# A change to a kernel

A Trainium2 kernel in raw Bass. Each change is traced through the code before it is run; then its result is given, and at the end why.

## The inputs

From the reference program:

~~~python
D_MODEL = 1024
BATCH = 1
SEQ = 512
DEPTH = 2
DEC_BATCH = 8
DEC_SEQ = 16
PAST_LEN = 256
CHUNK = 64
D_PLE = 256
D_FF = 2816
N_EVEN = (DEPTH + 1) // 2
N_ODD = DEPTH // 2
H_A = 4
DK_A = 128
DV_A = 128
CONV_A = 4
QKV_A = H_A * (2 * DK_A + DV_A)
H_B = 4
DK_B = 128
DV_B = 128
CONV_C = 3
MIX_EVEN = H_A * DV_A + H_B * DV_B
EPS = 1e-6
kernel_name = "hybrid_gdn_mlstm_shortconv_stream_step"
_drawn_inputs = setup_inputs
def setup_inputs(seed: int = 0) -> dict:
    key = jax.random.key(seed)
    ks = jax.random.split(key, 32)
    nrm = lambda k, s, sc: jax.random.normal(k, s, jnp.float32) * sc
    dt = jnp.exp(jax.random.uniform(ks[20], (N_EVEN, H_A), jnp.float32, np.log(1e-3), np.log(1e-1)))
    return {
        "x_prompt": nrm(ks[0], (BATCH, SEQ, D_MODEL), 1.0),
        "x_sample": nrm(ks[1], (DEC_BATCH, DEC_SEQ, D_MODEL), 1.0),
        "state_gdn_conv": nrm(ks[2], (N_EVEN, DEC_BATCH, CONV_A - 1, QKV_A), 1.0),
        "state_gdn_S": nrm(ks[3], (N_EVEN, DEC_BATCH, H_A, DK_A, DV_A), 0.1),
        "state_mlstm_C": nrm(ks[4], (N_EVEN, DEC_BATCH, H_B, DK_B, DV_B), 0.1),
        "state_mlstm_n": nrm(ks[5], (N_EVEN, DEC_BATCH, H_B, DK_B), 0.1),
        "state_mlstm_m": nrm(ks[6], (N_EVEN, DEC_BATCH, H_B), 1.0),
        "state_conv": nrm(ks[7], (N_ODD, DEC_BATCH, CONV_C - 1, D_MODEL), 1.0),
        "p_prompt": nrm(ks[8], (DEPTH, BATCH, SEQ, D_PLE), 1.0),
        "p_sample": nrm(ks[9], (DEPTH, DEC_BATCH, DEC_SEQ, D_PLE), 1.0),
        "norm_g": 1.0 + nrm(ks[10], (DEPTH, 4, D_MODEL), 0.02),
        "final_norm": 1.0 + nrm(ks[11], (D_MODEL,), 0.02),
        "ffn_w_gu": nrm(ks[12], (DEPTH, 2, D_MODEL, 2 * D_FF), D_MODEL ** -0.5),
        "ffn_w_d": nrm(ks[13], (DEPTH, 2, D_FF, D_MODEL), D_FF ** -0.5),
        "w_ple": nrm(ks[14], (DEPTH, D_PLE, D_MODEL), D_PLE ** -0.5),
        "w_ple_gate": nrm(ks[15], (DEPTH, D_MODEL, D_MODEL), D_MODEL ** -0.5),
        "w_in_even": nrm(ks[16], (N_EVEN, D_MODEL, sum(_even_split_sizes())), D_MODEL ** -0.5),
        "gdn_conv_w": nrm(ks[17], (N_EVEN, CONV_A, QKV_A), CONV_A ** -0.5),
        "gdn_a_log": jnp.log(jax.random.uniform(ks[18], (N_EVEN, H_A), jnp.float32, 1.0, 16.0)),
        "gdn_dt_bias": dt + jnp.log(-jnp.expm1(-dt)),
        "gdn_norm_w": 1.0 + nrm(ks[19], (N_EVEN, DV_A), 0.02),
        "mlstm_b_i": nrm(ks[21], (N_EVEN, H_B), 0.1),
        "mlstm_b_f": jnp.linspace(3.0, 6.0, H_B, dtype=jnp.float32)[None, :] + nrm(ks[22], (N_EVEN, H_B), 0.1),
        "mlstm_norm_w": 1.0 + nrm(ks[23], (N_EVEN, H_B * DV_B), 0.02),
        "w_out_even": nrm(ks[24], (N_EVEN, MIX_EVEN, D_MODEL), MIX_EVEN ** -0.5),
        "w_in_odd": nrm(ks[25], (N_ODD, D_MODEL, 3 * D_MODEL), D_MODEL ** -0.5),
        "conv_c_w": nrm(ks[26], (N_ODD, CONV_C, D_MODEL), CONV_C ** -0.5),
        "w_out_odd": nrm(ks[27], (N_ODD, D_MODEL, D_MODEL), D_MODEL ** -0.5),
    }
def setup_inputs(seed=0):
    import zlib
    import numpy as np
    out = dict(_drawn_inputs(seed))
    spreads = {}
    factors = {'final_norm': 2.824, 'gdn_norm_w': 6.08, 'mlstm_b_i': 4.322, 'mlstm_norm_w': 6.622}
    for name, (base, spread) in spreads.items():
        noise = np.random.default_rng([zlib.crc32(name.encode()), seed]).standard_normal(out[name].shape)
        drawn = base * np.exp(spread * noise) if base else spread * noise
        out[name] = __import__('jax').numpy.asarray(drawn.astype(out[name].dtype))
    for name, factor in factors.items():
        out[name] = (out[name] * factor).astype(out[name].dtype)
    return out
~~~

## The kernel

This version passes the check below. Parts that the changes do not touch are left out, as marked.

~~~python
import concourse.bass as bass
from concourse import mybir
from contextlib import ExitStack
def stream_step(nc, ins, outs):
    fp32 = mybir.dt.float32
    fp32r = mybir.dt.float32r
    ALU = mybir.AluOpType
    ACT = mybir.ActivationFunctionType
    P = 128
    BATCH, SEQ, D = ins["x_prompt"].shape
    DECB, DECT, _ = ins["x_sample"].shape
    DEPTH = ins["norm_g"].shape[0]
    DFF = ins["ffn_w_d"].shape[2]
    DPLE = ins["w_ple"].shape[1]
    HA, DK = ins["state_gdn_S"].shape[2:4]
# ... lines 16 to 32 left out
    with ctx:
# ... lines 34 to 152 left out
        def heads(i):
            return bank(i).rearrange("p (h t) -> p h t", h=HA)
# ... lines 155 to 162 left out
        def VS(i):
            return VS8[:, i, :].rearrange("p (h t) -> p h t", h=HA)
# ... lines 165 to 181 left out
        def W(i):
            return W9[:, i, 0:HA * P].rearrange("p (h t) -> p h t", h=HA)
# ... lines 184 to 241 left out
        o_summed = sem("o_summed")
        o_root = sem("o_root")
        o_inverse = sem("o_inverse")
        o_broad = sem("o_broad")
        o_used = sem("o_used")
        o_gated = sem("o_gated")
        o_high = sem("o_high")
        v_spread = sem("v_spread")
        c_product = sem("c_product")
        num_done = sem("num_done")
        u_first = sem("u_first")
        o_kept = sem("o_kept")
        gcol_kept = sem("gcol_kept")
        c_added = sem("c_added")
        s_added = sem("s_added")
        p_kept = sem("p_kept")
        n_moved = sem("n_moved")
        c_loaded = sem("c_loaded")
        m_final = sem("m_final")
        y_in = sem("y_in")
        y_copied = sem("y_copied")
        col_root = sem("col_root")
        y_dve = sem("y_dve")
        y_act = sem("y_act")
        ident_ready = sem("ident_ready")
        core = {k: sem("core_" + k) for k in (
            "bcast",
            "prod", "expin", "c0", "x0", "xt0",
            "gam", "eg",
            "kk", "np", "tr", "ktr",
            "kend", "ctl", "x6", "xr",
            "m1", "d2", "d", "ks",
            "m1c", "rtok", "utok",
            "rT", "rt", "u", "o",
            "uexp", "sup", "up")}
        Z_M1 = {1: 12, 2: 2, 3: 2, 4: 5, 5: 4, 6: 3}
        Z_D = {1: 0, 2: 2, 3: 2, 4: 2, 5: 2, 6: 4}
        ml_pe, ml_act, ml_dve = sem("ml_pe"), sem("ml_act"), sem("ml_dve")
        ML_PE = "gates qin qk floor vt kin kt num den up0 up1".split()
        ML_ACT = "gates qin floor vt kin kt den".split()
        ML_DVE = "gates qk q out up0 up1".split()
# ... lines 283 to 289 stand in the diff
        jobs = []
        block_job = []
        units = []
        pair_job = []
        pair_src = []
        def job(kind, n=None):
            jobs.append((kind, n))
            return len(jobs) - 1
        def blk(src, kt, kind):
            blocks.append((src, kt))
            block_job.append(job(kind, len(blocks) - 1))
            units.append(("block", len(blocks) - 1))
            return len(blocks) - 1
        def pair_blk(w, col):
            pair_src.append((w, col))
            pair_job.append((job("pair"), job("pair")))
            units.append(("pair", len(pair_src) - 1))
            return len(pair_src) - 1
        stages = []
        prod = 0
        def side(p):
            return [(xh, xl), (hh, hl)][p // 4]
        def other(p):
            return [(hh, hl), (xh, xl)][p // 4]
        def load_stage():
            nonlocal prod
            s = dict(kind="load", vec=job("vec"), x=[job("xT") for _ in range(KD)], cs=job("cs"), prod=0, tau=0)
            stages.append(s)
            prod = 1
        def ffn_stage(i, f, first_pair):
            nonlocal prod
            gu, dn = ins["ffn_w_gu"][i, f], ins["ffn_w_d"][i, f]
            j0 = 0
            for part, cnt in enumerate(PARTS):
                s = dict(kind="gu", count=cnt, norm=None, prod=prod - 1, first=part == 0, tau=ntau - 1, side=side(prod - 1))
                if part == 0:
                    s["g0"] = blk((gu, 0), KD, "gate")
                    if prod > 1:
# ... lines 328 to 340 left out
                s = dict(kind="down", n0=len(blocks), kt=cnt, last=last, scale=-0.5, hbase=first_pair + j0, layer=i, tau=None, hid=other(prod - 1),
# ... lines 342 to 370 left out
        s["gates"] = blk((None, 0), KD, "gates")
# ... lines 372 to 384 left out
        stages.append(dict(kind="down", n0=len(blocks), kt=KD, last=True, scale=1.0, hbase=pairs, prod=prod, g=2 * KD, tau=ntau, stored=16, split=True, hid=other(prod - 1)))
# ... lines 386 to 436 left out
        stages.append(dict(kind="down", n0=len(blocks), kt=KD, last=True, scale=1.0, hbase=pairs, prod=prod, g=6 * KD, tau=ntau, stored=18, hid=other(prod - 1)))
# ... lines 438 to 483 left out
        for kind, n in units:
# ... lines 485 to 495 left out
            for g, group in enumerate(slots):
                uses = [last_use[c] for c in group if last_use[c] is not None]
                hi_user[kind, n, g] = [(k, max(v for k_, v in uses if k_ == k)) for k in sorted({k for k, _ in uses})]
                for c in group:
                    last_use[c] = ("pair", 7 * n + ORDER.index(c) + 1) if kind == "pair" else ("block", done_at(block_job[n]))
# ... lines 501 to 514 left out
        def next_unit(n, by):
            at_ = units.index(("block", n)) + by
# ... lines 517 to 540 left out
        def _(sp):
# ... lines 542 to 557 left out
            def source(n):
                src, kt = blocks[n]
                if len(src) == 2:
                    return src[0].rearrange("(k p) c -> p k c", p=P)[:, :, src[1]:src[1] + P]
                return src[0][src[2]:src[2] + kt * P, src[1]:src[1] + P].rearrange("(k p) c -> p k c", p=P)
# ... lines 563 to 582 left out
            for s in stages:
# ... lines 584 to 589 left out
                elif s["kind"] in ("down", "ple", "odd_in", "even_in"):
                    count = {"down": KD, "ple": 2 * KD, "odd_in": 3 * KD, "even_in": 2 * NA + 1}[s["kind"]]
                    for n in range(max(ahead, s["n0"]), s["n0"] + count):
# ... lines 593 to 597 left out
                        if "p_layer" in s and n == s["n0"] + 3:
                            sp.wait_ge(prod_done, 7 * len([p for p in units[:units.index(("block", n))] if p[0] == "pair"]))
# ... lines 600 to 648 left out
        def _(pool):
# ... lines 650 to 679 left out
            def low(n, kt):
                slot = raw_pos["block", n]
                pool.wait_ge(hi_ready, n + 1)
                pool.tensor_tensor(ring(wlo, n), raw[:, slot, 0:kt, :], ring(whi, n).bitcast(fp32),
                                   ALU.subtract).then_inc(lo_ready, 1)
            n = 0
            while n < NB:
                kt = blocks[n][1]
# ... lines 688 to 695 left out
                low(n, kt)
                n += 1
        @block.tensor
        def _(pe):
# ... lines 700 to 705 left out
            def mm(n, hi, lo, first=None, part=None):
                j, kt = block_job[n], blocks[n][1]
                wh, wl = ring(whi, n), ring(wlo, n)
                k0, k1 = part or (0, kt)
# ... lines 710 to 712 left out
                for k in range(k0, k1):
# ... lines 714 to 719 left out
                    for c in range(2):
                        cs = slice(c * HT, (c + 1) * HT)
                        last = pe.matmul(ps[j % 4][:, c, 0:HT], wl[:, k], hi[:, k, cs], start=False, stop=(k == kt - 1))
                if k1 == kt:
# ... lines 724 to 811 left out
            def delta_tile(s, filled, t):
# ... lines 813 to 823 left out
                mlstm_part(t, "gates")
# ... lines 825 to 828 left out
                for l in range(1, L):
# ... lines 830 to 843 left out
                    for part in {1: ["qin"], 2: ["floor"], 3: ["kin"], 4: ["kt"], 5: ["den"], 6: ["up0"]}[l]:
# ... lines 845 to 852 left out
                    for part in {1: ["qk"], 2: ["vt"], 4: ["num"]}.get(l, []):
# ... lines 854 to 862 left out
                last.then_inc(core["rt"], 1)
                z_fill(s, filled, 6)
                pe.wait_ge(core["rtok"], t + 1)
# ... lines 866 to 880 left out
            def o_spread(q):
                out = ps[3] if q < HA else ps[1 + q % 2]
                pe.wait_ge(o_inverse, 1 + q // HA)
                if q == 0:
                    pe.wait_ge(ms_dve, MS_DVE.index("out") + 1)
# ... lines 886 to 889 left out
                else:
                    pe.wait_ge(o_used, q - 1)
                for c in range(2):
                    for off, w, row in norm_chunks(q, c):
                        last = pe.matmul(out[:, c, off:off + w], ident[0:6 * HA, row:row + 1].to_broadcast([6 * HA, P]), rrow[:, q // HA, 0:w],
                                         start=True, stop=True)
                last.then_inc(o_broad, 1)
            def sample_tile():
                t, w = NTILE - 1, DECT
                L = LVLS
                q, k = qkv[:, 0:HA, tile(t)], qkv[:, HA:2 * HA, tile(t)]
                li, l2 = (LVL - 1) * t, (LVL - 2) * t
                pe.wait_ge(core["prod"], t + 1)
                per_head(4, lambda h: k[:, h], lambda h: W(0)[:, h]).then_inc(core["kk"], 1)
                pe.wait_ge(z_out, 4 * t)
                per_head(5, lambda h: k[:, h], lambda h: q[:, h]).then_inc(core["np"], 1)
                pe.wait_ge(o_kept, 1)
                for h in range(HA):
                    last = pe.transpose(bank(2)[:, h * P:(h + 1) * P], k[:, h], ident[:])
                last.then_inc(core["ktr"], 1)
                pe.wait_ge(core["c0"], t + 1)
                for h in range(HA):
                    last = pe.transpose(bank(4)[:, h * P:(h + 1) * P], W(7)[:, h], ident[:])
                last.then_inc(core["tr"], 1)
                for l in range(1, L):
                    pe.wait_ge(core["ctl"], li + l)
                    if l == 1:
                        pe.wait_ge(core["x0"], t + 1)
                    else:
                        pe.wait_ge(core["x6"], l2 + l - 1)
                    per_head(0, lambda h: W(1)[:, h], lambda h: W(6)[:, h]).then_inc(core["m1"], 1)
                    if l == 1:
                        pe.wait_ge(core["xt0"], t + 1)
                    else:
                        sample_part({2: "gates", 3: "qin"}[l])
                    pe.wait_ge(core["m1c"], li + l)
                    if l > 1:
                        pe.wait_ge(core["xr"], li + l - 1)
# ... lines 928 to 936 stand in the diff
                    for b in range(DECB):
# ... lines 938 to 948 stand in the diff
                per_head(4, lambda h: W(7)[:, h], lambda h: W(8)[:, h]).then_inc(core["u"], 1)
                sample_part("kt")
                sample_num(1)
                pe.wait_ge(core["utok"], t + 1)
                per_head(0, lambda h: W(1)[:, h], lambda h: W(5)[:, h]).then_inc(core["o"], 1)
                state_c(0)
                sample_num(2)
                sample_num(3)
                sample_part("den")
                state_c(1)
                sample_part("nsum")
                o_sums(0)
                state_s(0)
                state_c(2)
                o_spread(0)
                state_s(1)
                o_spread(1)
                state_c(3)
                o_spread(2)
                state_s(2)
                o_spread(3)
                o_sums(HA)
                state_s(3)
                o_spread(4)
            def first_blocks(s):
                n, (hi, lo) = s["n0"], s["hid"]
                pe.wait_ge(o_used, HA)
                mm(n, hi, lo, first=(h_ready, s["hbase"]), part=(0, HA))
                o_spread(5)
                pe.wait_ge(ms_dve, MS_DVE.index("n") + 1)
                pe.wait_ge(o_root, 2)
                pe.transpose(bank(0)[0:HB, P:2 * P], pC[:, :, P], ident[:])
                for h in range(HB):
                    last = pe.transpose(bank(1)[0:DECB, h * P:(h + 1) * P], stc[:, h, :, P], ident[:])
                last.then_inc(n_moved, 1)
                o_spread(6)
                pe.wait_ge(states_done, 2)
                mm(n + 1, hi, lo, part=(0, HA))
# ... lines 987 to 990 left out
            def state_c(h):
                pe.wait_ge(v_spread, h + 1)
                if h == 0:
                    pe.wait_ge(p_kept, 1)
                    pe.wait_ge(ms_act, MS_ACT.index("kt") + 1)
                else:
                    pe.wait_ge(c_added, h)
                for c in range(2):
                    last = pe.matmul(ps[1][:, c, :], VS(6)[:, h], spread_v(h)[:, c * 4:(c + 1) * 4, :], start=True, stop=True)
                last.then_inc(c_product, 1)
            def state_s(h):
                if h == 0:
                    pe.wait_ge(u_first, 1)
                    pe.wait_ge(ms_dve, MS_DVE.index("n") + 1)
# ... lines 1005 to 1010 left out
            def sample_num(h):
# ... lines 1012 to 1014 left out
                if h == 0:
                    pe.wait_ge(ms_act, MS_ACT.index("vt") + 1)
                    pe.wait_ge(ms_dve, MS_DVE.index("q") + 1)
                pe.matmul(bank(7)[:, hs:hs + P], VS(5)[:, h], VS(3)[:, h], start=True, stop=False)
# ... lines 1019 to 1022 left out
            def sample_part(part):
                t = NTILE - 1
                q, k, v = (qkv[:, a:a + HB, tile(t)] for a in (8, 12, 20))
                if part == "gates":
                    pe.wait_ge(ml_dve, ml(ML_DVE, t - 1, "up1"))
                    spread(6, R2, 0, t)
                    last = pe.transpose(bank(7)[:, 0:P], R1[:, tile(t)], ident[:])
                elif part in ("qin", "floor", "kend"):
                    if part == "qin":
                        pe.wait_ge(gcol_kept, 1)
                    else:
                        pe.wait_ge(ms_act, MS_ACT.index("qin" if part == "floor" else "floor") + 1)
                    last = spread(7, R2, {"qin": 32, "floor": 64, "kend": 96}[part], t)
                elif part == "qk":
                    pe.wait_ge(ms_dve, MS_DVE.index("gates") + 1)
                    last = per_head(6, lambda h: k[:, h], lambda h: q[:, h])
                elif part == "vt":
                    pe.wait_ge(ms_dve, MS_DVE.index("qk") + 1)
                    for h in range(HB):
                        last = pe.transpose(bank(6)[:, h * P:(h + 1) * P], v[:, h], ident[:])
                elif part == "kt":
                    pe.wait_ge(ms_dve, MS_DVE.index("kend") + 1)
                    for h in range(HB):
                        last = pe.transpose(bank(6)[:, h * P:(h + 1) * P], VS(4)[:, h], ident[:])
                elif part == "den":
                    pe.wait_ge(ms_act, MS_ACT.index("kt") + 1)
                    pe.wait_ge(ms_dve, MS_DVE.index("nq") + 1)
                    for h in range(HB):
                        hs = h * P
                        pe.matmul(bank(6)[:, hs:hs + P], one[:].to_broadcast([P, P]), VS(3)[:, h], start=True, stop=False)
                        last = pe.matmul(bank(6)[:, hs:hs + P], one[:].to_broadcast([P, P]), VS(7)[:, h], start=False, stop=True)
                else:
                    pe.wait_ge(z_out, 4 * (NTILE - 1))
                    for h in range(HB):
                        last = pe.matmul(bank(5)[:, h * DECB:(h + 1) * DECB], VS(6)[:, h], bmask[:], start=True, stop=True)
                last.then_inc(ms_pe, 1)
            def mlstm_part(t, part):
# ... lines 1060 to 1065 left out
                if part == "gates":
# ... lines 1067 to 1070 left out
                elif part in ("qin", "floor", "kin"):
                    if part == "qin":
                        pe.wait_ge(ml_dve, ml(ML_DVE, t, "gates"))
                    else:
                        pe.wait_ge(ml_act, ml(ML_ACT, t, "qin" if part == "floor" else "floor"))
                    if part == "kin":
                        last = pe.transpose(bank(7)[:, 0:P], R2[:, tile(t)], ident[:])
                    else:
                        last = spread(7, R2, {"qin": 32, "floor": 64}[part], t)
                elif part == "qk":
                    last = per_head(6, lambda h: k[:, h], lambda h: q[:, h])
                elif part == "vt":
                    pe.wait_ge(ml_dve, ml(ML_DVE, t, "qk"))
                    for h in range(HB):
                        last = pe.transpose(bank(6)[:, h * P:(h + 1) * P], v[:, h], ident[:])
                elif part == "kt":
                    pe.wait_ge(ml_act, ml(ML_ACT, t, "vt"))
# ... lines 1088 to 1095 left out
                elif part == "den":
                    pe.wait_ge(ml_act, ml(ML_ACT, t, "kt"))
# ... lines 1098 to 1101 left out
                elif part == "up0":
                    pe.wait_ge(ml_act, ml(ML_ACT, t, "den"))
# ... lines 1104 to 1109 left out
            for s in stages:
# ... lines 1111 to 1132 left out
                elif kind == "down":
                    if s.get("split"):
                        first_blocks(s)
                    for o in range(2 if s.get("split") else 0, KD):
# ... lines 1137 to 1197 left out
        def _(act):
# ... lines 1199 to 1205 left out
            def prep(n):
                kt = blocks[n][1]
                act.wait_ge(raw_loaded[raw_pos["block", n]], 16 * raw_need["block", n])
                free_ring(("block", n, 0))
                if blocks[n][0][0] is None:
                    act.wait_ge(in_loaded[4], 2 * 16)
                    act.copy(ring(whi, n).rearrange("p k (q c) -> p k q c", q=4)[:, :, :, 0:4],
                             wg[:].rearrange("p k (q c) -> p k q c", q=4)).then_inc(hi_ready, 1)
                else:
                    act.copy(ring(whi, n), raw[:, raw_pos["block", n], 0:kt, :]).then_inc(hi_ready, 1)
            def prep_pair(p, g):
# ... lines 1217 to 1221 left out
                act.copy(group_ring(whi, g), group_raw(p, g)).then_inc(pair_hi, 1)
# ... lines 1223 to 1235 left out
            def x_back(t, j, g):
# ... lines 1237 to 1239 left out
                act.activation(xg_back[:, i % 2], x[:, j, HT:T], ACT.Copy, scale=vec1[:, g + j:g + j + 1]).then_inc(back_ready, 1)
            def tau_round(t, i):
                act.wait_ge(tau_ready, KH * t + i + 1)
                act.copy(tau_hi[:, i], tau_row[:, i]).then_inc(tau_high, 1)
            def x_high(p, j, g):
                act.activation(side(p)[0][:, j, :], x[:, j, :], ACT.Copy, scale=vec1[:, g + j:g + j + 1]).then_inc(xg_hi, 1)
            def produce(p, j, g, ready=x_new, last=False):
# ... lines 1247 to 1254 left out
                elif g is None:
                    act.activation(yg[:, j, :], x[:, j, :], ACT.Copy, scale=vec1[:, DEPTH * 4 * KD + j:DEPTH * 4 * KD + j + 1]).then_inc(y_in, 1)
            def y_copy(s, q):
                j = s["y"][q]
                act.wait_ge(job_done, done_at(j))
                own(act.copy(ystage[:, 0:4, q * P:(q + 1) * P], ps[j % 4][:, 0, :].rearrange("p (t c) -> p t c", c=P)).then_inc(act_own, 1), act_own)
                own(act.copy(ystage[:, 4, q * P:(q + 1) * P], ps[j % 4][:, 1, 0:P]).then_inc(y_copied, 1), y_copied)
                act.sem_inc(slot_free[j % 4], 1)
            def norm_root(s):
                j = s["norm"]
                act.wait_ge(job_done, done_at(j))
                own(act.activation(halves(r[:]), ps[j % 4][:, :, 0:HT], ACT.Sqrt, scale=1.0 / D, bias=eps[:]).then_inc(root_ready, 1), root_ready)
# ... lines 1267 to 1271 left out
            def head_root(s, q, j, scale):
# ... lines 1273 to 1275 left out
                own(act.activation(halves(root[:]), ps[j % 4][:, :, 0:HT], ACT.Sqrt, scale=scale, bias=eps[:]).then_inc(hn_root, 1), hn_root)
                act.sem_inc(slot_free[j % 4], 1)
            def mlstm_part(t, part):
                if part == "gates":
                    act.wait_ge(ml_dve, ml(ML_DVE, t, "gates"))
                else:
                    act.wait_ge(ml_pe, ml(ML_PE, t, part))
                if part == "gates":
                    last = act.activation(V(0), V(0), ACT.Exp)
                elif part in ("qin", "floor"):
                    last = act.activation(V({"qin": 1, "floor": 2}[part]), heads(7), ACT.Exp)
                elif part == "kin":
                    last = act.activation(kcol[:, 0:4], bank(7)[:, 96:96 + HB], ACT.Exp)
                elif part == "vt":
                    last = act.copy(V8[:, 5, :].rearrange("p (h c) -> p h c", h=HB)[:, :, 0:P], heads(6))
                elif part == "kt":
                    act.wait_ge(ml_act, ml(ML_ACT, t, "kin"))
                    for h in range(HB):
                        last = act.activation(V(6)[:, h], heads(6)[:, h], ACT.Copy, scale=kcol[:, h:h + 1])
# ... lines 1295 to 1297 left out
            for s in stages:
                kind = s["kind"]
                if kind == "load":
# ... lines 1301 to 1307 left out
                    for q, j in enumerate(s["x"]):
                        act.wait_ge(job_done, done_at(j))
                        own(act.copy(x[:, q, 0:SEQ], ps[j % 4][:, 0, :]).then_inc(act_own, 1), act_own)
                        own(act.copy(x[:, q, SEQ:T], ps[j % 4][:, 1, 0:P]).then_inc(x_copied, 1), x_copied)
# ... lines 1312 to 1322 left out
                elif kind == "gu":
                    p0, count, n0 = s["p0"], s["count"], s["n0"]
                    def copy_part(p, at_, out, src):
                        act.wait_ge(prod_done, 7 * p + at_)
                        act.copy(out, src).then_inc(pair_copied, 1)
# ... lines 1328 to 1330 left out
                    def high(q):
                        act.wait_ge(hid_ready, s["act_h"] + q + 1)
                        act.copy(other(s["prod"])[0][:, q, :], hf[:]).then_inc(hid_high, 1)
# ... lines 1334 to 1395 left out
                elif kind == "even_in":
# ... lines 1397 to 1411 left out
                    own(act.activation(small[0:4, 4:5], small[0:4, 0:1], ACT.Exp).then_inc(act_own, 1), act_own)
                    rows_ = [(dt_[0:4, 0:T], hf_[0:4, 0:T], sq_[0:4, 0:T], small[0:4, 1:2], 1.0),
                             (fg_[0:4, 0:T], hi_[0:4, 0:T], ct_[0:4, 0:T], small[0:4, 5:6], -1.0)]
                    for a, b_, c, bias, sgn in rows_:
                        own(act.activation(b_, a, ACT.Abs, bias=bias, scale=sgn).then_inc(act_own, 1), act_own)
                    for a, b_, c, bias, sgn in rows_:
                        own(act.activation(b_, b_, ACT.Exp, scale=-1.0).then_inc(act_own, 1), act_own)
                    prep_next(n + NA + 2, 2)
                    for a, b_, c, bias, sgn in rows_:
                        own(act.activation(b_, b_, ACT.Ln, bias=1.0).then_inc(act_own, 1), act_own)
                        own(act.activation(c, a, ACT.Relu, bias=bias, scale=sgn).then_inc(row_act, 1), row_act)
# ... lines 1423 to 1432 left out
                elif kind == "core":
                    z0 = s["z0"]
                    def z_copy(half):
# ... lines 1436 to 1441 left out
                        act.copy(z_at(Z_ORDER[i], c), bank([5, 5, 4, 5][half % 4])[:, 0:HT].rearrange("p (i j) -> p i j", i=4)).then_inc(z_out, 1)
                        if c:
                            act.sem_inc(slot_free[j % 4], 1)
                    for t in range(NTILE - 1):
# ... lines 1446 to 1449 left out
                        act.activation(W(1), W(1), ACT.Exp).then_inc(core["gam"], 1)
                        act.activation(W(2), heads(1), ACT.Exp)
                        act.activation(kcol[:, 4:8], gcols[:, GC - HA:GC], ACT.Exp).then_inc(core["eg"], 1)
                        z_copy(4 * t)
                        for l in range(1, L):
                            act.wait_ge(core["m1"], li + l)
                            act.copy(W(8), heads(0)).then_inc(core["m1c"], 1)
                            for part in {1: ["gates", "qin"], 2: ["floor"], 3: ["vt", "kin"], 4: ["kt"], 5: ["den"]}.get(l, []):
# ... lines 1458 to 1463 left out
                        act.wait_ge(core["rt"], t + 1)
                        act.copy(W(8), heads(4)).then_inc(core["rtok"], 1)
                        act.wait_ge(core["u"], t + 1)
                        act.copy(W(1), heads(3)).then_inc(core["utok"], 1)
                        z_copy(4 * t + 3)
                    t = NTILE - 1
                    li = (LVL - 1) * t
                    def spread_state(h):
                        if h == 2:
                            act.wait_ge(c_product, 1)
                        for b in range(DECB):
                            last = act.activation(spread_v(h)[:, b, :], VS(5)[:, h], ACT.Copy, scale=bmask[:, b:b + 1])
                        last.then_inc(v_spread, 1)
                    def spread_correction(h):
                        act.wait_ge(c_product, 2) if h == 1 else act.wait_ge(core["sup"], h - 1)
                        for b in range(DECB):
                            last = act.activation(spread_u(h)[:, b, :], W(1)[:, h], ACT.Copy, scale=bmask[:, b:b + 1])
                        last.then_inc(core["uexp"], 1)
                    def o_square(first):
                        act.wait_ge(o_new, 1 + first // HA)
                        if first:
                            act.wait_ge(o_summed, 1)
                        for q in range(first, first + HA):
                            act.activation(o_squares(q), halves(qkv[:, 16 + q, :]), ACT.Square).then_inc(o_squared, 1)
                    def o_roots(first):
                        act.wait_ge(o_summed, 1 + first // HA)
                        act.activation(rrow[:, first // HA], bank(1 - first // HA)[0:6 * HA, 0:P], ACT.Sqrt, scale=1.0 / P,
                                       bias=eps[0:6 * HA, :]).then_inc(o_root, 1)
                    act.wait_ge(core["o"], t)
                    act.copy(qkv[:, 16:16 + HA, (t - 1) * P:t * P], heads(2)).then_inc(o_kept, 1)
                    act.wait_ge(core["expin"], t + 1)
                    for h in range(HA):
                        own(act.activation(W(1)[:, h], heads(1)[:, h], ACT.Relu, scale=-1.0, bias=gcols[:, h:h + 1]).then_inc(act_own, 1), act_own)
                    act.activation(W(1), W(1), ACT.Exp, scale=-1.0).then_inc(core["gam"], 1)
                    act.activation(W(2), heads(1), ACT.Exp)
                    act.activation(kcol[:, 4:8], gcols[:, GC - HA:GC], ACT.Exp).then_inc(core["eg"], 1)
                    for l in range(1, LVLS):
                        act.wait_ge(core["m1"], li + l)
                        act.copy(W(8), heads(0)).then_inc(core["m1c"], 1)
                    act.wait_ge(ms_dve, MS_DVE.index("gates") + 1)
# ... lines 1504 to 1521 stand in the diff
                    act.copy(W(1), heads(4)).then_inc(core["utok"], 1)
                    act.wait_ge(ms_pe, MS_PE.index("kt") + 1)
                    act.copy(VS(6), heads(6)).then_inc(ms_act, 1)
                    spread_state(1)
                    o_square(0)
                    spread_state(2)
                    act.wait_ge(ms_pe, MS_PE.index("den") + 1)
                    act.activation(VS(0), heads(6), ACT.Abs).then_inc(ms_act, 1)
                    act.wait_ge(core["utok"], t + 1)
                    spread_correction(1)
                    spread_state(3)
                    o_roots(0)
                    spread_correction(2)
                    o_square(HA)
                    prep(z0 + 9)
                    spread_correction(3)
                    def o_cast(q):
                        if q % HA == 0:
                            act.wait_ge(o_gated, q + HA)
                        act.copy(hh[:, q, :], qkv[:, 16 + q, :]).then_inc(o_high, 1)
                    for q in range(HA):
                        o_cast(q)
                    o_roots(HA)
                    act.wait_ge(n_moved, 1)
                    act.copy(nout[0:HB, 0:P], bank(0)[0:HB, P:2 * P]).then_inc(states_done, 1)
                    act.copy(nout[0:DECB, P:], bank(1)[0:DECB, :]).then_inc(states_done, 1)
                    for q in range(HA, 2 * HA):
                        o_cast(q)
                elif kind == "ple":
                    end = s["n0"] + 2 * KD - 1
                    def ahead_of(n):
                        if n < end:
                            prep_next(n, 3)
                    def finish(o):
                        produce(s["next"], o, s["g"] if s["i"] + 1 < DEPTH else None, last=o == KD - 1)
                        if s["tau"] is not None and o % 2 == 0:
                            x_back(s["tau"], o, s["g"])
                            if o:
# ... lines 1560 to 1564 left out
                    for at_, (what, o) in enumerate(s["order"]):
                        n = s["n0"] + at_
                        if what == "emb":
                            j = block_job[n]
                            act.wait_ge(job_done, done_at(j))
                            own(act.copy(halves(sig[:, o, :]), ps[j % 4][:, :, 0:HT]).then_inc(emb_copied, 1), emb_copied)
# ... lines 1571 to 1589 left out
                elif kind == "final":
                    j = s["norm"]
                    act.wait_ge(job_done, done_at(j))
                    act.activation(gcol[:, 0:NTILE], ps[j % 4][:, 0, 0:NTILE], ACT.Sqrt, scale=1.0 / D, bias=eps[:]).then_inc(col_root, 1)
                    act.wait_ge(y_dve, 1)
                    for t in range(1, NTILE, 2):
                        act.activation(ystage[:, t, :], ystage[:, t, :], ACT.Copy, scale=gcol[:, t:t + 1]).then_inc(y_act, 1)
        @block.vector
        def _(dve):
# ... lines 1599 to 1729 left out
            def delta_tile(t):
# ... lines 1731 to 1734 left out
                mlstm_part(t, "gates")
                for l in range(1, LVL):
# ... lines 1737 to 1739 left out
                    for part in {1: ["qk"], 2: ["q"]}.get(l, []):
# ... lines 1741 to 1757 left out
            def sample_tile():
# ... lines 1759 to 1762 left out
                scale = float(DK) ** -0.5
                L = LVLS
                li, l2 = (LVL - 1) * t, (LVL - 2) * t
                def ms(ins_):
                    own(ins_.then_inc(ms_dve, 1), ms_dve)
# ... lines 1768 to 1770 left out
                own(dve.tensor_tensor(W(0), k, heads(0), ALU.mult).then_inc(core["prod"], 1), core["prod"])
                mul(v, v, heads(0))
                dve.wait_ge(core["gam"], t + 1)
                mul(W(5), W(1), over_heads(incl[:, 1, :]))
                dve.wait_ge(core["kk"], t + 1)
                mul(W(4), heads(4), W(5))
                own(dve.tensor_tensor(W(7), W(4), over_heads(level[:, 0, :]), ALU.mult).then_inc(core["c0"], 1), core["c0"])
                masked(1, li)
                dve.wait_ge(core["tr"], t + 1)
                own(dve.tensor_tensor(W(6), over_heads(ident[:]), heads(4), ALU.subtract).then_inc(core["x0"], 1), core["x0"])
                dve.wait_ge(core["eg"], t + 1)
                dve.wait_ge(core["ktr"], t + 1)
                o1(dve.tensor_tensor(W(3), heads(2), kcol[:, 4:8].unsqueeze(2).to_broadcast([P, HA, P]), ALU.mult))
                own(dve.tensor_tensor(W(7), over_heads(ident[:]), W(7), ALU.subtract).then_inc(core["xt0"], 1), core["xt0"])
                mlstm_part(t - 1, "up1")
                dve.wait_ge(core["m1c"], li + 1)
                masked(2, li)
                dve.wait_ge(core["d2"], l2 + 1)
                own(dve.tensor_tensor(W(6), W(6), heads(2), ALU.subtract).then_inc(core["x6"], 1), core["x6"])
                dve.wait_ge(core["d"], li + 1)
                own(dve.tensor_tensor(W(7), W(7), heads(1), ALU.subtract).then_inc(core["xr"], 1), core["xr"])
                keep_state(t - 1, gcol)
                dve.wait_ge(core["m1c"], li + 2)
                masked(3, li)
                dve.wait_ge(core["d2"], l2 + 2)
                own(dve.tensor_tensor(W(6), W(6), heads(2), ALU.subtract).then_inc(core["x6"], 1), core["x6"])
                dve.wait_ge(ms_pe, MS_PE.index("gates") + 1)
                dve.wait_ge(job_done, done_at(block_job[core_stage["z0"] + 7]))
                own(dve.tensor_copy(gcol[:, 4:8], bank(7)[:, 96:100]).then_inc(gcol_kept, 1), gcol_kept)
                dve.wait_ge(core["d"], li + 2)
                own(dve.tensor_tensor(W(7), W(7), heads(1), ALU.subtract).then_inc(core["xr"], 1), core["xr"])
                dve.wait_ge(core["np"], t + 1)
                mul(q, q, W(2))
                mul(k, W(0), W(2))
                for h in range(HB):
                    ins_ = dve.tensor_scalar(VS(0)[:, h], heads(6)[:, h], gcol[:, 4 + h:5 + h], 0.0, ALU.add, ALU.min)
                    (ms if h == HB - 1 else o1)(ins_)
                dve.wait_ge(core["d"], li + 3)
                own(dve.tensor_tensor(W(7), W(7), heads(1), ALU.subtract).then_inc(core["xr"], 1), core["xr"])
# ... lines 1810 to 1817 stand in the diff
                z_scale(4 * t - 1)
                dve.wait_ge(c_loaded, 32 * HB)
                for h in range(HB):
                    ins_ = dve.tensor_tensor(VS(7)[:, h].rearrange("p (b t) -> p b t", t=DECT), bq[:, h].rearrange("p (b t) -> p b t", t=DECT),
                                             stc[:, h, :, P:MW].to_broadcast([P, DECB, DECT]), ALU.mult)
                    (ms if h == HB - 1 else o1)(ins_)
                dve.wait_ge(core["ks"], t + 1)
                o1(dve.memset(pick, 0.0))
                o1(dve.memset(pick[:, 6 * HA - 1:6 * HA], 1.0))
# ... lines 1827 to 1832 stand in the diff
                dve.wait_ge(ms_act, MS_ACT.index("kend") + 1)
                ms(dve.tensor_tensor(VS(4), VS(4), bk, ALU.mult))
                def last_of(gate_):
                    return gate_.rearrange("p (b t) -> p b t", t=DECT)[:, :, DECT - 1:DECT].to_broadcast([P, DECB, P])
                def decay_s(h):
                    mul(sg[:, h], sg[:, h], last_of(W(2)[:, h]))
                def decay_c(h):
                    dve.wait_ge(num_done, h + 1)
                    mul(stc[:, h, :, 0:P], stc[:, h, :, 0:P], last_of(VS(1)[:, h]))
                def add_c(h):
                    dve.wait_ge(c_product, h + 1)
                    for c in range(2):
                        sm = c_added if c else dve_own
                        own(dve.tensor_tensor(stc[:, h, 4 * c:4 * c + 4, 0:P], stc[:, h, 4 * c:4 * c + 4, 0:P],
                                              ps[1][:, c, :].rearrange("p (b v) -> p b v", v=P), ALU.add).then_inc(sm, 1), sm)
                def add_s(h):
                    dve.wait_ge(core["sup"], h + 1)
                    for c in range(2):
                        sm = s_added if c else dve_own
                        own(dve.tensor_tensor(sg[:, h, 4 * c:4 * c + 4], sg[:, h, 4 * c:4 * c + 4],
                                              ps[2][:, c, :].rearrange("p (b v) -> p b v", v=P), ALU.add).then_inc(sm, 1), sm)
                def inverse(i):
                    dve.wait_ge(o_root, 1 + i)
                    own(dve.reciprocal(rrow[:, i], rrow[:, i]).then_inc(o_inverse, 1), o_inverse)
                c1 = NV2 - 1 - HB
                def normalise(q_):
                    o = qkv[:, 16 + q_, :]
                    w_ = vec2[:, NV2 - 1:NV2] if q_ < HA else vec2[:, c1 + q_ - HA:c1 + q_ - HA + 1]
                    out = ps[3] if q_ < HA else ps[1 + q_ % 2]
                    dve.wait_ge(o_broad, q_ + 1)
                    own(dve.scalar_tensor_tensor(halves(o), halves(o), w_, out[:, :, 0:HT], ALU.mult, ALU.mult).then_inc(o_used, 1), o_used)
                    dve.wait_ge(z_act, q_ + 1)
                    o4 = o.rearrange("p (c i j) -> p c i j", c=2, i=4)
                    own(dve.tensor_tensor(o4, o4, z_both(q_), ALU.mult).then_inc(o_gated, 1), o_gated)
                def low(q_):
                    dve.wait_ge(o_high, q_ + 1)
                    own(dve.tensor_tensor(hl[:, q_, :], qkv[:, 16 + q_, :], hh[:, q_, :].bitcast(fp32), ALU.subtract).then_inc(h_ready, 1), h_ready)
                for h in range(HA):
# ... lines 1871 to 1880 left out
                dve.wait_ge(ms_act, MS_ACT.index("den") + 1)
                o1(dve.tensor_tensor(VS(0), VS(0), VS(2), ALU.max))
                o1(dve.reciprocal(VS(0), VS(0)))
                own(dve.tensor_tensor(bv, heads(7), VS(0), ALU.mult).then_inc(o_new, 1), o_new)
                add_c(1)
                dve.wait_ge(ms_pe, MS_PE.index("nsum") + 1)
                n_, ends = stc[:, :, :, P], VS(1).rearrange("p h (b t) -> p h b t", t=DECT)[:, :, :, DECT - 1]
                mul(W(0)[:, :, 0:DECB], n_, ends)
                ms(dve.tensor_tensor(n_, W(0)[:, :, 0:DECB], bank(5)[:, 0:HB * DECB].rearrange("p (h b) -> p h b", h=HB), ALU.add))
# ... lines 1890 to 1911 left out
            def mlstm_part(t, part):
                z = slice(t * P, (t + 1) * P)
                q, k, v = (qkv[:, a:a + HB, z] for a in (8, 12, 20))
                scale = float(DK) ** -0.5
                if part == "gates":
                    dve.wait_ge(ml_pe, ml(ML_PE, t, "gates"))
# ... lines 1918 to 1921 left out
                elif part == "qk":
                    dve.wait_ge(ml_act, ml(ML_ACT, t, "gates"))
                    mul(V(0), V(0), incl[:, 0, :].unsqueeze(1).to_broadcast([P, HB, P]))
                    dve.wait_ge(ml_pe, ml(ML_PE, t, "qk"))
                    own(dve.scalar_tensor_tensor(V(3), heads(6), scale, V(0), ALU.mult, ALU.mult).then_inc(ml_dve, 1), ml_dve)
                elif part == "q":
                    dve.wait_ge(ml_act, ml(ML_ACT, t, "qin"))
                    o1(dve.memset(V8[:, 5, :].rearrange("p (h c) -> p h c", h=HB)[:, :, P:MW], 1.0))
                    own(dve.scalar_tensor_tensor(q, q, scale, V(1), ALU.mult, ALU.mult).then_inc(ml_dve, 1), ml_dve)
                elif part == "out":
                    dve.wait_ge(ml_act, ml(ML_ACT, t, "den"))
# ... lines 1933 to 1943 left out
            for s in stages:
# ... lines 1945 to 2060 left out
                elif kind == "down":
                    for o in range(KD):
# ... lines 2063 to 2065 left out
                        if s["scale"] < 0:
                            mul(halves(ut[:]), P2(j), halves(r[:]))
                            free(j)
                            own(dve.scalar_tensor_tensor(x[:, o, :], ut[:], s["scale"], x[:, o, :], ALU.mult, ALU.add).then_inc(sm, 1), sm)
                        else:
                            own(dve.scalar_tensor_tensor(halves(x[:, o, :]), P2(j), s["scale"], halves(x[:, o, :]),
# ... lines 2072 to 2301 left out
    conv, S, C = (arrays["in_state_" + k].shape for k in ("gdn_conv", "gdn_S", "mlstm_C"))
# ... lines 2303 to 2311 left out
~~~

## The check

Each version is built for the chip and then run in the instruction-level simulator with its race detector on. The run must end, and the outputs must be finite and agree with the reference within bounds. A version can fail by a data race, a semaphore race, a deadlock, NaN or inf, wrong values, a read of memory that it has not written, or a refusal by the build. The simulator fills memory that was never written with NaN and refuses most reads of bytes that still belong to an earlier tile.

## Change 1, to the kernel above

~~~diff
--- before.py
+++ after.py
@@ -283,7 +283,7 @@
         ms_pe, ms_act, ms_dve = sem("ms_pe"), sem("ms_act"), sem("ms_dve")
         MS_PE = "gates qin floor qk kend vt kt den nsum".split()
         MS_ACT = "gates qin floor kend vt kt den".split()
-        MS_DVE = "gates qk q nq kend n out".split()
+        MS_DVE = "gates q nq qk kend n out".split()
         def ml(steps, t, name):
             return len(steps) * t + steps.index(name) + 1
         blocks = []
@@ -928,9 +928,6 @@
                     if l < L - 1:
                         per_head(2, lambda h: W(7)[:, h], lambda h: W(8)[:, h]).then_inc(core["d2"], 1)
                     per_head(1, lambda h: W(8)[:, h], lambda h: W(7)[:, h]).then_inc(core["d"], 1)
-                sample_part("floor")
-                sample_part("qk")
-                sample_part("kend")
                 pe.wait_ge(core["xr"], li + L - 1)
                 pe.wait_ge(states_loaded, 16 * HA)
                 for h in range(HA):
@@ -938,11 +935,14 @@
                         both = qkv[:, h:h + HA + 1:HA, SEQ + b * w:SEQ + (b + 1) * w]
                         last = pe.matmul(state_products(h)[:, :, b * w:(b + 1) * w], sg[:, h, b, :], both, start=True, stop=True)
                 last.then_inc(core["ks"], 1)
-                sample_part("vt")
+                sample_part("floor")
+                sample_part("qk")
                 pe.wait_ge(core["rT"], t + 1)
                 for h in range(HA):
                     last = pe.transpose(bank(4)[:, h * P:(h + 1) * P], W(6)[:, h], ident[:])
                 last.then_inc(core["rt"], 1)
+                sample_part("kend")
+                sample_part("vt")
                 pe.wait_ge(c_loaded, 32 * HB)
                 sample_num(0)
                 pe.wait_ge(core["rtok"], t + 1)
@@ -1504,18 +1504,18 @@
                     act.activation(VS(0), VS(0), ACT.Exp).then_inc(ms_act, 1)
                     act.wait_ge(ms_pe, MS_PE.index("qin") + 1)
                     act.activation(VS(1), heads(7), ACT.Exp).then_inc(ms_act, 1)
-                    act.wait_ge(ms_pe, MS_PE.index("floor") + 1)
-                    act.activation(VS(2), heads(7), ACT.Exp).then_inc(ms_act, 1)
-                    act.wait_ge(ms_pe, MS_PE.index("kend") + 1)
-                    act.activation(VS(4), heads(7), ACT.Exp).then_inc(ms_act, 1)
                     for q in range(2 * HA):
                         if q % HA == 0:
                             act.wait_ge(z_scaled, 4 * (NTILE - 1) if q else 10)
                         act.activation(z_both(q), z_both(q), ACT.Silu if q < HA else ACT.Sigmoid).then_inc(z_act, 1)
+                    act.wait_ge(ms_pe, MS_PE.index("floor") + 1)
+                    act.activation(VS(2), heads(7), ACT.Exp).then_inc(ms_act, 1)
+                    act.wait_ge(core["rt"], t + 1)
+                    act.copy(W(8), heads(4)).then_inc(core["rtok"], 1)
+                    act.wait_ge(ms_pe, MS_PE.index("kend") + 1)
+                    act.activation(VS(4), heads(7), ACT.Exp).then_inc(ms_act, 1)
                     act.wait_ge(ms_pe, MS_PE.index("vt") + 1)
                     act.copy(VS(5), heads(6)).then_inc(ms_act, 1)
-                    act.wait_ge(core["rt"], t + 1)
-                    act.copy(W(8), heads(4)).then_inc(core["rtok"], 1)
                     act.wait_ge(ms_act, MS_ACT.index("vt") + 1)
                     spread_state(0)
                     act.wait_ge(core["u"], t + 1)
@@ -1810,8 +1810,6 @@
                 mul(W(5), heads(5), W(5))
                 dve.wait_ge(ms_act, MS_ACT.index("gates") + 1)
                 mul(VS(0), VS(0), incl[:, 1, :].unsqueeze(1).to_broadcast([P, HB, P]))
-                dve.wait_ge(ms_pe, MS_PE.index("qk") + 1)
-                ms(dve.scalar_tensor_tensor(VS(3), heads(6), scale, VS(0), ALU.mult, ALU.mult))
                 dve.wait_ge(ms_act, MS_ACT.index("qin") + 1)
                 ms(dve.scalar_tensor_tensor(bq, bq, scale, VS(1), ALU.mult, ALU.mult))
                 z_scale(4 * t - 2)
@@ -1827,6 +1825,8 @@
                 for h in range(HA):
                     sm = core["rT"] if h == HA - 1 else dve_own
                     own(dve.tensor_tensor(W(6)[:, h], v[:, h], state_products(h)[:, 1], ALU.subtract).then_inc(sm, 1), sm)
+                dve.wait_ge(ms_pe, MS_PE.index("qk") + 1)
+                ms(dve.scalar_tensor_tensor(VS(3), heads(6), scale, VS(0), ALU.mult, ALU.mult))
                 for h in range(HA):
                     sm = p_kept if h == HA - 1 else dve_own
                     own(dve.tensor_copy(W(4)[:, h], state_products(h)[:, 0]).then_inc(sm, 1), sm)
~~~

### Trace

1. Hunks in order.
 - `MS_DVE`: from `gates qk q nq ...` to `gates q nq qk kend n out`, so q moves 3→2, nq 4→3 and qk 2→4. gates 1 and kend 5 stay.
 - PE: `floor`, `qk`, `kend` (banks 7, 6, 7) leave the place before `ks`. `floor` and `qk` now follow `ks`. `kend` and `vt` follow the `rt` transposes in bank 4.
 - ACT: the Silu/Sigmoid loop moves before the `floor` Exp (VS(2)). The `rtok` copy to W(8) moves before the `kend` Exp (VS(4)) and `vt` (VS(5)).
 - DVE: the product into VS(3) leaves its place before `bq`.
 - DVE: it returns between `rT` and `p_kept`.

2. Do increments match the new list? DVE issues gates (VS(0), h=3), q (`bq`), nq (VS(7), h=3), qk (VS(3)), kend (VS(4)): values 1, 2, 3, 4, 5. PE issues gates, qin, floor, qk, kend, vt: `ms_pe` 1 to 6, as `MS_PE` says. ACT issues gates, qin, floor, kend, vt: 1 to 5, as `MS_ACT` says. Each counter has one producing engine in these lines.

3. Weakened wait: `sample_num(0)` waits `MS_DVE.index("q") + 1`, now 2 where it was 3, yet its matmul reads VS(3), value 4. Can it run early? PE's earlier `vt` waits `MS_DVE.index("qk") + 1` = 4. That wait stands ahead on the same PE queue, so VS(3), `bq` and VS(7) are complete. `den` waits nq = 3 and is covered by the same 4.

4. Bank 6. `gates` spreads into it, and DVE reads all heads before `ms_dve` reaches 1. `qk` waits for 1 and overwrites. DVE reads `heads(6)` after `ms_pe` ≥ 4 and raises 4. `vt` waits for 4, then writes. ACT copies VS(5) after `ms_pe` ≥ 6. `kt` waits `ms_dve` 5. DVE reaches 5 only after `ms_act` ≥ 4, which does not cover ACT's `vt` read of bank 6 (5). PE has passed `sample_num(0)`, whose `MS_ACT.index("vt") + 1` = 5 closes that.

5. Bank 7. `floor` waits `ms_act` 2, after the qin Exp has read it. `kend` waits 3, after the floor Exp. `sample_num(0)` waits 5, beyond kend's 4. Every overwrite follows its reader.

6. Can `ks` now meet a bank still in use? `state_products` is defined in lines left out. The `p_kept` wait in `state_c(0)`, before it writes `ps[1]`, points at that pair. `ks` keeps its `xr` and `states_loaded` waits. Moving `floor` and `qk` behind it puts them in banks 7 and 6. Had the products been there, the version before would have overwritten unread `qk` and `kend` results, and it passes. DVE's `p_kept` copies are later now, but they precede DVE's kend (5). `kt` waits 5, ahead of `o` and `state_c`. `rt` in bank 4 waits only `rT`, as before.

7. Deadlock? PE after the level loop: `xr` 3 needs only d and DVE; `ks` is issued; `floor` needs ACT qin, whose PE part ran at l = 3; `qk` needs DVE gates. DVE meanwhile does q, two `z_scale` calls, nq after `c_loaded`, then waits `ks` and raises `rT` without needing `qk`. It then waits `ms_pe` 4, already issued by PE without an `rT` wait. No cycle there.

8. ACT: the gate loop waits `z_scaled` 10, then 16. DVE's `z_scale(4 * t - 2)` and `z_scale(4 * t - 1)` (14 and 15) stand before `rT` and after waits for ACT gates and qin, both above the loop. Then floor (PE issued), then `rt`: PE needs `rT` only. Then kend: PE waits `ms_act` 3, given before ACT waits `rt`. Then vt: PE waits `ms_dve` 4. PE then waits `ms_act` 5, then `rtok`, raised earlier. DVE's kend waits `ms_act` 4, reachable without it. The `c_loaded` producer is left out; no printed line ties it to the moved parts.

9. Buffers held longer. VS(0): DVE masks it, then reads it for VS(3) later. The next writer is ACT's Abs after `ms_pe` den, which PE issues after waiting `ms_dve` 4. Ordered. DVE between them writes `bq`, the targets of the two `z_scale` calls, VS(7), `pick` and W(6), none named VS(0). The mask-to-read pair passes through `mul` and later waits on DVE.

10. W(8): the `rtok` copy waits `rt`, behind PE's last `d` matmul reading W(8). The Trainium skill's TensorE page says matmuls complete in program order, so that read is over. PE reads W(8) for `u` after `rtok`. VS(2) is read by DVE after ACT den; VS(4) after `ms_act` 4.

11. Operands are unchanged, with one PSUM input in the VS(3) instruction. Moving Silu before Exp also changes table loads.

12. The riskiest new access is PE's VS(3) read behind a wait lowered to 2. It is closed by `vt`'s wait for qk at 4. Residual doubt lies in the left-out aliases and the `c_loaded` producer. The forecast is a pass.

Verdict before the run: it passes the check (chance of passing: 87 in 100).

### Result

The version failed with a data race.

~~~text
RaceCondition: Single-core race (core 0)
READ(qkv_55) without proper synchronization with prior op WRITE(qkv_55) which is DVE instruction #814, but this READ is only synchronized with DVE instructions through #811.
Prior Instruction I-26436 : DVE TensorScalarPtr wait:S[ms_act]>=2 out=[dt.float32@qkv_55_set+5632:[[15360, 128], [640, 4], [1, 128]]] in=[dt.float32@qkv_55_set+5632:[[15360, 128], [640, 4], [1, 128]], 0.08838834764831845, dt.float32@VS8_80_set+512:[[4096, 128], [1, 512]]] op0=AluOpType.mult reverse0=False op1=AluOpType.mult reverse1=False apply_transpose=False is_tensor_scalar_addr=False is_scalar_tensor_tensor=True is_tensor_tensor_scan=False negate_second_output=False  update:S[ms_dve]++1
Current Instruction I-7558 :  PE Matmult wait:S[ms_dve]>=1 out=[dt.float32@ps3_set:[[1024, 128], [1, 128]]] in=[dt.float32@qkv_55_set+5632:[[15360, 128], [1, 128]], dt.float32@qkv_55_set+8192:[[15360, 128], [1, 128]]] start_tensor_calc=True stop_tensor_calc=True tile_size=(128, 128) tile_position=(0, 0) 
~~~

## Trying a fix

The current instruction is PE's `qk` matmul into bank 6. Its operands start at 8 * 640 + 512 = 5632 and 12 * 640 + 512 = 8192, the sample tile's q and k. It waits only `ms_dve` >= 1 (gates). The prior instruction, DVE #814, scales `bq` in place by 0.0883 and VS(1); the read is synchronized only through #811. Formerly DVE waited `ms_pe` for `qk` before this write. Moving the VS(3) pair below `rT` took that wait away, so `bq` may be overwritten before the matmul reads it, although VS(3) needs unscaled q. A repair needs `qk` read, then `bq` written. Merely putting the wait back would deadlock: PE's `qk` now follows `ks`. Moving `bq` and its reader, the VS(7) product, behind VS(3) keeps the PE moves; `MS_DVE` must follow.

~~~diff
--- before.py
+++ after.py
@@ -284,5 +284,5 @@
         MS_PE = "gates qin floor qk kend vt kt den nsum".split()
         MS_ACT = "gates qin floor kend vt kt den".split()
-        MS_DVE = "gates q nq qk kend n out".split()
+        MS_DVE = "gates qk q nq kend n out".split()
         def ml(steps, t, name):
             return len(steps) * t + steps.index(name) + 1
@@ -1812,12 +1812,7 @@
                 mul(VS(0), VS(0), incl[:, 1, :].unsqueeze(1).to_broadcast([P, HB, P]))
                 dve.wait_ge(ms_act, MS_ACT.index("qin") + 1)
-                ms(dve.scalar_tensor_tensor(bq, bq, scale, VS(1), ALU.mult, ALU.mult))
                 z_scale(4 * t - 2)
                 z_scale(4 * t - 1)
                 dve.wait_ge(c_loaded, 32 * HB)
-                for h in range(HB):
-                    ins_ = dve.tensor_tensor(VS(7)[:, h].rearrange("p (b t) -> p b t", t=DECT), bq[:, h].rearrange("p (b t) -> p b t", t=DECT),
-                                             stc[:, h, :, P:MW].to_broadcast([P, DECB, DECT]), ALU.mult)
-                    (ms if h == HB - 1 else o1)(ins_)
                 dve.wait_ge(core["ks"], t + 1)
                 o1(dve.memset(pick, 0.0))
@@ -1828,4 +1823,9 @@
                 dve.wait_ge(ms_pe, MS_PE.index("qk") + 1)
                 ms(dve.scalar_tensor_tensor(VS(3), heads(6), scale, VS(0), ALU.mult, ALU.mult))
+                ms(dve.scalar_tensor_tensor(bq, bq, scale, VS(1), ALU.mult, ALU.mult))
+                for h in range(HB):
+                    ins_ = dve.tensor_tensor(VS(7)[:, h].rearrange("p (b t) -> p b t", t=DECT), bq[:, h].rearrange("p (b t) -> p b t", t=DECT),
+                                             stc[:, h, :, P:MW].to_broadcast([P, DECB, DECT]), ALU.mult)
+                    (ms if h == HB - 1 else o1)(ins_)
                 for h in range(HA):
                     sm = p_kept if h == HA - 1 else dve_own
~~~

DVE now writes `bq` after its wait for `ms_pe` >= 4, which covers the `qk` read. The counts become gates 1, qk 2, q 3, nq 4, kend 5, so `vt`, `sample_num(0)` and `den` wait for the right values. `rT` needs none of the moved work, and PE issues `qk` before waiting for `rT`, so no cycle appears. Keeping the `qin` and `c_loaded` waits preserves what followed them. The remaining risk is an alias in left-out lines or a second hidden race. Chance of passing: 88 in 100.

The patched version passed the check.

The pass confirms that writing `bq` behind the wait for `qk` closes the race; the patched version was not run on a chip. It cures the fault. The cause's "would deadlock" is false: PE's `ks` needs `xr` 3, raised before the `bq` write, and `states_loaded`, whose producer is left out and untouched; `floor` needs `ms_act` 2 and `qk` needs `ms_dve` 1, so `qk` issues without that write. Restoring the wait alone was not tried. The patch gives up the overlap of `bq` and VS(7) with `ks`.

## Why change 1 failed

The deciding rule is that a read and a write of the same bytes on two engines must be ordered by semaphores, directly or through a chain of waits. The Trainium skill's page "Trainium Architecture — The Big Picture" says engines run in parallel and synchronise only through semaphores. Before the change, DVE's wait `MS_PE.index("qk") + 1` ahead of the in-place product gave that order. A chip would be harmed: `qk` may read `q` already multiplied by `scale` and VS(1), and the scores would then come out wrong (not run).

The trace in hindsight. No step visited the pair. Step 3 asked whether PE's later reads of `bq` come too early. Step 9 listed the `bq` write only as not touching VS(0). Neither asked who still had to read the old `q`. Step 7 recorded the failing order itself, DVE doing q before waiting for `ms_pe` 4, and used it only to exclude a deadlock. Step 12 then ranked the VS(3) read as the riskiest access.

The definition of `bq` is in lines left out, but the printed part `q` of `mlstm_part` on DVE scales `qkv` rows 8 up in place in the same form, so the alias could be suspected, and the message confirms it. The rest was printed: the `per_head(6, ...)` read behind a wait for gates, against an in-place product that had lost the wait ahead of it.

The values 1 to 6 of `ms_pe` and 1 to 5 of `ms_dve` in step 2 recount correctly, but agreement of a counter with its list says nothing about operands. Steps 4 and 5 hold for the banks, as does the `vt` cover in step 3. The patched version keeps the order of the PE and ACT parts, and step 7's finding that `qk` is issued without waiting for `rT` still holds there.

To carry over. When a wait and its consumer move below an in-place write on the same queue, check each SBUF operand of the instruction that was waited for, not only its output bank: the removed wait may have been the only thing that kept the write behind another engine's read.
